# A change to a kernel

A Trainium2 kernel in raw Bass. Each change is traced through the code before it is run; then its result is given, and at the end why.

## The inputs

From the reference program:

~~~python
D_MODEL = 1024
BATCH = 1
SEQ = 256
DEPTH = 2
GRID_W = 64
CTX_LEN = 256
D_FF = 2816
MIX_W = D_MODEL
A_W = MIX_W // 2
B_W = MIX_W - A_W
GMLP_GROUPS = 4
GMLP_CH = A_W // GMLP_GROUPS
GMLP_CHUNK = 128
HGRN_HEADS = 4
HGRN_K = B_W // HGRN_HEADS
HGRN_V = B_W // HGRN_HEADS
HGRN_CHUNK = 64
IN_W = 2 * A_W + 5 * B_W
N_MOD = 9
EPS = 1e-6
POS_THETA = 10000.0
_first_inputs = first_inputs
_narrow_inputs = first_inputs
HEAD_DIM = 128
BLOCK = 128
NEG_INF = -1e30
RET_HEADS = D_MODEL // 256
RET_DK = 128
RET_DV = 256
RET_CHUNK = 128
RET_THETA = 10000.0
SWA_HEADS = D_MODEL // HEAD_DIM
SWA_KV_HEADS = 2
WINDOW = 128
T5_BUCKETS = 32
T5_MAX_DIST = 128
AX_HEADS = D_MODEL // HEAD_DIM
AX_KV_HEADS = 2
AX_THETA = 10000.0
D_FF_2 = 4 * D_MODEL
N_EVEN = (DEPTH + 1) // 2
N_ODD = DEPTH // 2
RET_Q = RET_HEADS * RET_DK
RET_V = RET_HEADS * RET_DV
SWA_Q = SWA_HEADS * HEAD_DIM
SWA_KV = SWA_KV_HEADS * HEAD_DIM
EVEN_IN = 2 * RET_Q + 2 * RET_V + SWA_Q + 2 * SWA_KV
def setup_inputs(seed=0):
    out = dict(first_inputs(seed))
    for name, value in second_inputs(seed + 1).items():
        if name != "x":
            out[name + "_2"] = value
    return out
def setup_inputs(seed=0):
    import zlib
    import numpy as np
    out = dict(_drawn_inputs(seed))
    spreads = {}
    factors = {'norm_mix_2': 3.181,
     'ret_norm_2': 8.0,
     'swa_q_norm_2': 8.0,
     'swa_k_norm_2': 8.0,
     'swa_sink_2': 8.0,
     't5_table_2': 4.087,
     'ax_q_norm_2': 8.0,
     'ax_k_norm_2': 8.0,
     'norm_mlp_2': 3.478}
    for name, (base, spread) in spreads.items():
        noise = np.random.default_rng([zlib.crc32(name.encode()), seed]).standard_normal(out[name].shape)
        drawn = base * np.exp(spread * noise) if base else spread * noise
        out[name] = __import__('jax').numpy.asarray(drawn.astype(out[name].dtype))
    for name, factor in factors.items():
        out[name] = (out[name] * factor).astype(out[name].dtype)
    return out
~~~

## The kernel

This version passes the check below. Parts that the changes do not touch are left out, as marked.

~~~python
from contextlib import ExitStack
import numpy as np
import concourse.bass as bass
from concourse import mybir
from concourse.alu_op_type import AluOpType as ALU
F32 = mybir.dt.float32
F32R = mybir.dt.float32r
U8 = mybir.dt.uint8
ACT = mybir.ActivationFunctionType
AXX = mybir.AxisListType.X
P = 128
D = 1024
KB = D // P
# ... lines 14 to 17 left out
SLOT = KB * 256
EPS = 1e-6
# ... lines 20 to 23 left out
ADA_PER_LAYER = 72
ADA_UNITS = 2 * ADA_PER_LAYER
# ... lines 26 to 28 left out
PRM = {}
# ... lines 30 to 33 left out
    PRM[_name] = _at
    _at += _n
PRM_N = _at
def plan_slots():
    plan, slot, unit, ada = [], 0, 0, ADA_START
    def phase(kind, slots, units, rate=0, **more):
# ... lines 40 to 49 left out
    def ffn(l, which, rate, tokens):
        do_norm(gain=("g_ffn1", "g_ffn2")[which], layer=l, mods=(0 + 6 * which, 1 + 6 * which), tokens=tokens,
                first=(l == 0 and which == 0))
# ... lines 53 to 68 left out
        do_norm(gain="g_mix", layer=l, mods=(3, 4), tokens=both, first=False)
# ... lines 70 to 75 left out
    def do_late_norm(gain, l, final=False):
# ... lines 77 to 88 left out
    for this, after in zip(plan, plan[1:] + [dict(kind=None)]):
# ... lines 90 to 92 left out
    for this in plan:
        if this["kind"] == "norm":
            this["by_stream"] = this["tokens"] == 512 and not this["first"]
    for this, after in zip(plan, plan[1:] + [dict(kind=None)]):
        this["ends_by_stream"] = after.get("by_stream", False)
        after["begins_by_stream"] = this.get("by_stream", False)
    for before, this in zip(plan, plan[1:]):
# ... lines 100 to 103 left out
def shape_constants():
# ... lines 105 to 120 left out
    rows = np.arange(NL // 64).astype(np.float32)[:, None] * freq
    cols = np.arange(64).astype(np.float32)[:, None] * freq
# ... lines 123 to 158 left out
class Tally:
# ... lines 160 to 163 left out
    def skip(self, sem, by=1):
        self.n[id(sem)] = self.at(sem) + by
    def take(self, sem, by=1):
        self.skip(sem, by)
        self.eng.wait_ge(sem, self.at(sem))
def build(nc, T):
    ctx = ExitStack()
    with ctx:
# ... lines 172 to 199 left out
        ADA = place("ADA", [P, KB, 256], F32, aAda)
        RSTD = place("RSTD", [P, 512])
        S2 = place("S2", [P, 2, 512], F32, aT)
# ... lines 203 to 211 left out
        PR = place("PR", [P, PRM_N])
        SC = place("SC", [P, KB, 32], F32, aSmall + 1024)
        MODS = place("MODS", [P, 9, KB, 2])
        MT = place("MT", [P, KB, 2])
# ... lines 216 to 227 left out
        Zada = place("Zada", [P, 7, KB, 256], F32, aZ)
# ... lines 229 to 237 left out
        V, I = Ztm[:, 0], Ztm[:, 3]
# ... lines 239 to 254 left out
        ROWS = place("ROWS", [P, 2, 256])
# ... lines 256 to 277 left out
        def bank(i):
            return PSA[:, i, :]
        scratch = nc.dram_tensor("scratch_bias", (HEADS, P * 513), F32, kind="Internal")
        bounds_rows = nc.dram_tensor("scratch_bounds", (24, P), F32, kind="Internal")
# ... lines 282 to 285 left out
        ada_landed, zada_landed = sem("ada_landed"), [sem(f"zada_landed{i}") for i in range(7)]
        ada_used, rows_copied, ada_done = sem("ada_used"), sem("rows_copied"), sem("ada_done")
        par_landed, sums_landed, x_landed = sem("par_landed"), sem("sums_landed"), sem("x_landed")
# ... lines 289 to 293 left out
        sq_ready, sq_used = sem("sq_ready"), sem("sq_used")
        var_ready, std_ready = sem("var_ready"), sem("std_ready")
# ... lines 296 to 314 left out
        mods_read = sem("mods_read")
# ... lines 316 to 323 left out
        def repeat(eng, n, body, loop=True, first=0):
            if loop and n > first + 1:
                with eng.Fori(first, n) as i:
                    body(i)
            else:
                for i in range(first, n):
                    body(i)
# ... lines 331 to 334 left out
        def cols(ap, m):
            return ap.unsqueeze(2).to_broadcast([P, ap.shape[-1], m])
# ... lines 337 to 346 left out
        def unit_bank(u):
            return (2 * u + 4) % 8
        def late_gain(ph, kb):
            g = PRM[ph["gain"]] + KB * ph["layer"] + kb
            return GG[:, kb:kb + 1] if ph["final"] else PR[:, g:g + 1]
        def token_major(ph, i):
            if ph["kind"] == "w_in":
                return {0: 4, 1: 4, 2: 4, 3: 4 if ph["layer"] == 0 else 2}.get(i // 2, 0)
# ... lines 355 to 360 stand in the diff
        def _(sp):
            sp.dma_start(PR[:], T["params"]).then_inc(par_landed, 16)
            sp.dma_start(SMALL[:, 0:2], T["c_small"][:, 0:2 * P].rearrange("p (a f) -> p a f", a=2)).then_inc(par_landed, 16)
            sp.dma_start(SC[:], T["cond"].rearrange("p (k s) -> p k s", k=KB)).then_inc(par_landed, 16)
            def weight_load(slot, j):
# ... lines 366 to 382 stand in the diff
                sp.dma_start(HOT[:], T["c_hot"]).then_inc(hot_landed, 16)
                sp.dma_start(T5[0:32, :], T["t5"]).then_inc(hot_landed, 16)
                stage(0)
            def stage(l):
                sp.dma_start(WS[:], T["ws"][l]).then_inc(ws_landed, 16)
                sp.dma_start(BS[:], T["bs"][l].partition_broadcast(P).rearrange("p (g t) -> p g t", g=4))\
                    .then_inc(ws_landed, 16)
            def tables():
                sp.wait_ge(bias_stored, 16)
                sp.dma_start(TAB, T["c_tables"].rearrange("p (a t) -> p a t", a=8)).then_inc(tab_landed, 16)
                sp.dma_start(LG[:, 0, :], T["decay"].partition_broadcast(P)).then_inc(tab_landed, 16)
                sp.dma_start(SINK8[:], T["sink"].partition_broadcast(P)).then_inc(bc_landed, 16)
            def bias_table():
                sp.dma_start(SMALL[:, 2:3], T["c_small"][:, 2 * P:3 * P].rearrange("p (a f) -> p a f", a=1)).then_inc(bc_landed, 16)
                sp.dma_start(TB[:], bass.AP(scratch, 127, [[512, P], [513 * P, HEADS], [1, 384]])).then_inc(bias_landed, 16)
            def bounds(ph):
                sp.wait_ge(bounds_stored, 16)
                sp.wait_ge(mm_done, ph["slot"])
                rows = bounds_rows.ap().rearrange("(q n) x -> q (n x)", q=3)
                for q in range(2):
                    sp.dma_start(LBT[:, q], rows[q].partition_broadcast(P).rearrange("p (d x) -> p d x", d=2))\
                        .then_inc(lb_landed, 16)
                sp.dma_start(LBK[:], rows[2].partition_broadcast(P).rearrange("p (d x) -> p d x", d=2)).then_inc(lb_landed, 16)
            def ada_load(g):
                sp.wait_ge(ada_used, g)
                sp.dma_start(ADA[:], T["w_ada"][bass.ds(g, 1)].rearrange("u p f -> p (u f)")
                             .rearrange("p (k c) -> p k c", k=KB)).then_inc(ada_landed, 16)
            for ph in PLAN:
# ... lines 411 to 414 left out
                if "slots" in ph:
                    def body(it, ph=ph, first=False):
                        for j in range(2):
                            slot = it * 2 + (ph["slot"] + j)
                            if behind_mixer(ph) and it == 1 and j == 0:
                                sp.wait_ge(osum_ready, 4 if ph["layer"] == 0 else 6)
                            if not first:
                                sp.wait_ge(lo_ready[0], slot + 1)
                                sp.wait_ge(lo_ready[1], slot + 1)
                                weight_load(slot, j)
                            if ph["kind"] == "w_in" and ph["layer"] == 1 and it == 1 and j == 0:
                                bounds(ph)
                            if behind_mixer(ph) and ph["layer"] == 1 and it == 1 and j == 1:
                                bias_table()
                        if has_ada(ph, it):
                            ada_load(ada_group(ph, it))
# ... lines 431 to 433 left out
                if ph["kind"] == "gate" and ph["layer"] == 0 and ph["mod"] == 8:
                    sp.wait_ge(gate_made, 1)
                    stage(1)
            sp.wait_ge(bank_read[0], END_UNIT + BANK_CREDIT)
            sp.wait_ge(bank_read[1], END_UNIT + BANK_CREDIT)
            sp.dma_start(T["out"].rearrange("(k p) t -> p k t", p=P), X[:, :, 0:NL]).then_inc(out_done, 16)
            sp.wait_ge(out_done, 16)
        @block.tensor
        def _(pe):
# ... lines 443 to 450 left out
            def ada_rows(out, src):
# ... lines 452 to 454 left out
                mm.then_inc(ada_used, 1)
            def ada_columns(col, buf):
                for c in range(2):
                    mm = pe.matmul(MODP[:, bass.ds(col + 2 * c, 2)], ROWS[:, buf, P * c:P * c + P], sel,
                                   start=True, stop=True)
                mm.then_inc(ada_done, 1)
            def ada_turn(ph, it):
                pe.wait_ge(mods_read, n.at(mods_read))
                pe.wait_ge(ada_landed, it * 16 + 16 * (ph["ada"] // 2 - 6))
                ada_rows(ADAR, ADA)
            def ada_finish(ph, it):
                pe.wait_ge(rows_copied, it + (ph["ada"] // 2 + 1))
                ada_columns(it * 4 + 2 * (ph["ada"] % ADA_HELD), 0)
            def fm_slot(slot, par, j, N, src_hi, src_lo, nk=KB, start=True, stop=True, each=None, k0=0):
                for kb in range(k0, nk):
# ... lines 470 to 472 left out
                    for m in range(2):
                        w = slice(P * m, P * m + P)
# ... lines 475 to 477 left out
            def tm_slot(slot, par, j, blocks, rows, each=None):
                per, (h_hi, h_lo) = blocks // 2, rows
                for r in range(per):
                    for kb in range(KB):
                        if r == 0:
                            slot_half(slot, kb)
                            if each is not None:
                                each(kb)
                        for m in range(2):
                            tb = per * m + r
                            t = slice(P * tb, P * tb + P)
                            mm = three(bank(2 * par + m)[:, 256 * r:256 * r + 256], h_hi[:, kb, t], h_lo[:, kb, t],
                                       WH[:, j, kb, :], WL[:, j, kb, :], kb == 0, kb == KB - 1)
                return mm
            def column_sums(out, start=True, stop=True, N=512):
                n.take(sq_ready)
                buf = S2[:, n.squares % 2, 0:N]
                n.squares += 1
# ... lines 496 to 513 stand in the diff
                    if ph["feeds"] and ph["feeds"]["final"]:
                        column_sums(bank(6)[:, 0:ph["tokens"]], kb == 0, kb == KB - 1, ph["tokens"])
            def stream_sums(u):
                for kb in (2 * u, 2 * u + 1):
                    n.take(sq_ready)
                    buf = S2[:, n.squares % 2, :]
                    n.squares += 1
                    for s, t in streams(512):
                        mm = pe.matmul(bank(5 - s)[:, 0:NL], ones, buf[:, t], start=(kb == 0), stop=False)
                    mm.then_inc(sq_used, 1)
            def part_sums(u, s):
                for kb in (2 * u, 2 * u + 1):
                    column_sums(bank(5 - s)[:, 0:NL], False, kb == KB - 1, NL)
            def units_by_stream(ph):
                kin = ph["kin"]
                def part(u, s, ms=(0, 1)):
                    j, t = u % 2, streams(512)[s][1]
                    for m in ms:
                        w = slice(P * m, P * m + P)
# ... lines 533 to 553 left out
            def factor_columns():
                pe.wait_ge(r_ready, n.at(r_ready) + 1)
                n.skip(r_ready)
                for tb in range(2):
                    mm = pe.matmul(bank(5)[:, 2 * tb:2 * tb + 2], RSTD[0:1, P * tb:P * tb + P], ones[0:1, 0:2],
                                   start=True, stop=True)
                mm.then_inc(rcol_mm, 1)
            def weights_phase(ph, normed, before):
                kind, N = ph["kind"], ph["tokens"]
                hbase = n.at(h_ready)
                loop = kind not in ("w_in", "in_even", "in_odd")
                def h_block(kb):
                    pe.wait_ge(h_ready, hbase + kb + 1)
                g_blocks = ph.get("kin", 0) * ph.get("per", 1)
                g_step = 2 if before in ("even", "odd") else 1
                gbase = n.at(gl_ready) - g_blocks // g_step
# ... lines 570 to 580 stand in the diff
                            mm = tm_slot(slot, j, j, tm, rows_of(ph), each)
                        elif kind == "down":
                            g_hi, g_lo = (G2H, G2L) if ph["gate"] is None else (GH, GL)
                            mm = fm_slot(slot, j, j, N, lambda kb: g_hi[:, kb, 0:N], lambda kb: g_lo[:, kb, 0:N],
                                         nk=ph["kin"], each=g_block if j == 0 else None,
                                         k0=4 if behind_mixer(ph) and not 2 * it + j > 1 else 0)
                        else:
                            h_hi, h_lo = rows_of(ph)
                            mm = fm_slot(slot, j, j, N, lambda kb: h_hi[:, kb, 0:N], lambda kb: h_lo[:, kb, 0:N], each=each)
                        mm.then_inc(mm_done, 1)
                        if (ph["squares"] or ph["feeds"]) and 2 * it + j:
                            if ph["ends_by_stream"]:
                                stream_sums(0)
                            else:
                                unit_sums(ph, 2 * it + j - 1)
                        if begins and j == 0:
                            unit_sums(ph["late"]["fed_by"], 3)
                        if ph["late"] and not loop and 2 * it + j == 2:
                            factor_columns()
                        if has_ada(ph, it):
                            (ada_finish if j else ada_turn)(ph, it)
                        if kind == "w_in":
                            spatial_gate(ph, jj)
                        if kind == "in_even":
                            behind_slot(jj)
# ... lines 606 to 638 left out
                def body_of_two_slot_units(it):
                    for v in range(2):
                        pe.wait_ge(bank_read[v], it * 2 + (ph["unit"] + BANK_CREDIT))
                        for j in range(2):
                            mm = fm_slot(it * 4 + (ph["slot"] + 2 * v + j), v, j, NL, lambda kb: G2H[:, 8 * j + kb, :],
                                         lambda kb: G2L[:, 8 * j + kb, :], start=(j == 0), stop=(j == 1),
                                         each=(lambda kb: g_block(8 * j + kb)) if v == 0 else None)
# ... lines 646 to 648 left out
                def units_by_half():
                    ready = n.at(gl_ready) - 8
                    for half in range(2):
                        for u in range(4):
# ... lines 653 to 657 left out
                            for kb in range(KB):
# ... lines 659 to 662 left out
                                for m in range(2):
                                    w = slice(P * m, P * m + P)
# ... lines 665 to 671 left out
                elif kind == "down" and ph["per"] == 2:
                    repeat(pe, ph["slots"] // 4, body_of_two_slot_units, ph is not PLAN[-1] and not ph["feeds"])
                elif ph["late"]:
                    body(0, True)
                    repeat(pe, ph["slots"] // 2, body, loop, first=1)
                elif ph["begins_by_stream"]:
                    pair_by_stream()
                    repeat(pe, ph["slots"] // 2, body, loop, first=1)
# ... lines 680 to 685 stand in the diff
                    n.skip(gl_ready, ph["blocks"])
                if kind == "mlp_up":
                    n.skip(gl_ready, 16)
                if kind == "in_even":
                    n.skip(gl_ready, 8)
            def read_out(ph):
                for p in range(2):
                    pe.wait_ge(bank_read[p], ph["unit"] + BANK_CREDIT)
# ... lines 694 to 858 left out
            def query_sums(i):
# ... lines 860 to 865 left out
                mm.then_inc(sq_used, 1)
# ... lines 867 to 912 left out
            def kept_sums():
                for h in range(4):
# ... lines 915 to 918 left out
                    mm.then_inc(sq_used, 1)
# ... lines 920 to 924 left out
            def attention(ph):
                q0, k0, v0 = 0, 8, 10
                column_sums(bank(0))
                for i in range(4):
# ... lines 929 to 934 left out
                    mm.then_inc(sq_used, 1)
# ... lines 936 to 962 left out
                n.skip(gl_ready, 4)
            def first_rows(g):
                if g == 0:
                    pe.wait_ge(cond_ready, 1)
                if g >= 2:
                    pe.wait_ge(rows_copied, g - 1)
                if g < 7:
                    pe.wait_ge(zada_landed[g], 16)
                else:
                    pe.wait_ge(ada_landed, 16)
# ... lines 973 to 979 stand in the diff
            for i, ph in enumerate(PLAN):
                kind = ph["kind"]
                if kind == "norm":
                    norm(ph)
                elif kind == "mixer":
                    mixer(ph)
                elif kind == "odd":
# ... lines 987 to 996 left out
                elif kind == "gate":
                    n.skip(mods_read)
# ... lines 999 to 1004 left out
        def _(act):
            n = Tally(act)
            def link(ins):
                ins.then_inc(act_chain, 1)
                n.take(act_chain)
            def split_hi(landings, j):
                act.wait_ge(w_landed[j], landings)
                for h in range(2):
                    act.activation(WH[:, j, 4 * h:4 * h + 4, :], RAW[:, j, 4 * h:4 * h + 4, :], ACT.Copy)\
                        .then_inc(hi_ready, 1)
# ... lines 1015 to 1020 left out
            def square(dst_n, src, scale=1.0):
                if n.squares >= 2:
                    act.wait_ge(sq_used, n.squares - 1)
                act.activation(S2[:, n.squares % 2, 0:dst_n], src, ACT.Square, scale=scale).then_inc(sq_ready, 1)
# ... lines 1025 to 1028 left out
            def norm_by_stream(ph):
# ... lines 1030 to 1035 left out
                def root(s):
                    r = RSTD[:, streams(512)[s][1]]
                    n.take(var_ready)
                    act.activation(r, r, ACT.Sqrt).then_inc(std_ready, 1)
                def high(s, kbs):
                    t = streams(512)[s][1]
                    for kb in kbs:
                        n.take(t_ready)
                        act.activation(HH[:, kb, t], T2[:, kb % 2, t], ACT.Identity,
                                       bias=MODS[:, ph["mods"][0], kb, s:s + 1]).then_inc(hh_ready, 1)
# ... lines 1046 to 1051 left out
                after_slot(down, 1, 1, 2)
                high(1, range(3, 7))
                squares(3, 0)
                high(1, range(7, KB))
                root(0)
                high(0, range(KB))
            def norm(ph):
                N = ph["tokens"]
# ... lines 1060 to 1079 stand in the diff
                def body(it):
                    after_slot(ph, it, 0, 2)
                    act.wait_ge(bank_read[1], it * 2 + u0)
                    for m in range(2):
                        act.activation(S2[:, m, 0:N], bank(m)[:, 0:N], ACT.Silu).then_inc(bank_read[0], 1)
                    after_slot(ph, it, 1, 2)
                    for m in range(2):
                        act.wait_ge(bank_read[1], it * 2 + (u0 + m + 1))
                        act.activation(blk(GH, it * 2 + m, slice(0, N)), T2[:, m, 0:N], ACT.Copy).then_inc(gh_ready, 1)
                repeat(act, ph["slots"] // 2, body)
            def late_root(ph):
                n.take(var_ready)
                r = RSTD[:, 0:2 * NL if ph["final"] else NL]
                act.activation(r, r, ACT.Sqrt).then_inc(std_ready, 1)
            def mlp_up(ph):
                before = n.at(dve_to_act)
                def body(it, begins=False):
                    for j in range(2):
                        after_slot(ph, it, j, 2)
                        if begins and j == 0:
                            late_root(ph["late"])
                        c = slice(256 * j, 256 * j + 256)
                        for m in range(2):
                            act.wait_ge(dve_to_act, it * 4 + (before + 1 + 2 * j + m))
                            act.activation(blk(G2H, it * 4 + (2 * j + m), slice(0, NL)), S2[:, m, c], ACT.Square)\
                                .then_inc(gh_ready, 1)
# ... lines 1106 to 1137 left out
            def down(ph):
# ... lines 1139 to 1141 left out
                def body(it):
                    for s in range(2 * ph["per"]):
                        after_slot(ph, it, s, 2 * ph["per"])
                        if ph["squares"] and s % ph["per"] == ph["per"] - 1:
                            v = s // ph["per"]
                            act.wait_ge(bank_read[v], it * 2 + (ph["unit"] + 2 + BANK_CREDIT))
                            for m in range(2):
                                act.wait_ge(sq_used, it * 4 + (sq0 + 2 * v + m - 1))
                                act.activation(S2[:, (sq0 + m) % 2, 0:N], blk(X, it * 4 + (2 * v + m), slice(0, N)), ACT.Square)\
                                    .then_inc(sq_ready, 1)
# ... lines 1152 to 1194 left out
            def behind_slot(ph, i):
# ... lines 1196 to 1199 left out
                def root(x):
                    n.take(dve_to_act)
                    act.activation(x, x, ACT.Sqrt).then_inc(act_to_dve, 1)
# ... lines 1203 to 1271 left out
            def prepare(ph, i):
# ... lines 1273 to 1288 left out
                if i == 8:
                    vs = VS[:, 0:4 * (N // P)]
                    n.take(dve_to_act)
                    act.activation(vs, vs, ACT.Sqrt).then_inc(act_to_dve, 1)
# ... lines 1293 to 1300 left out
            def mixer(ph):
# ... lines 1302 to 1354 left out
                act.activation(VS[:, 0:4 * tbs], VS[:, 0:4 * tbs], ACT.Sqrt).then_inc(std_ready, 1)
# ... lines 1356 to 1369 left out
            def attention(ph):
# ... lines 1371 to 1374 left out
                act.activation(RSTD[:], RSTD[:], ACT.Sqrt).then_inc(act_to_dve, 1)
                n.take(dve_to_act)
                act.activation(QS[:], QS[:], ACT.Sqrt).then_inc(act_to_dve, 1)
# ... lines 1378 to 1418 left out
        def _(pool):
            def split_lo(slot, j):
                pool.wait_ge(hi_ready, slot * 2 + 2)
                for kb in range(4, KB):
                    ins = pool.tensor_tensor(WL[:, j, kb, :], RAW[:, j, kb, :], WH[:, j, kb, :].bitcast(F32), ALU.subtract)
                ins.then_inc(lo_ready[1], 1)
# ... lines 1425 to 1431 left out
        def _(dve):
            n = Tally(dve)
            def link(ins):
                ins.then_inc(dve_chain, 1)
                n.take(dve_chain)
            def split_lo(slot, j):
                dve.wait_ge(hi_ready, slot * 2 + 1)
                dve.tensor_tensor(WL[:, j, 0:4, :], RAW[:, j, 0:4, :], WH[:, j, 0:4, :].bitcast(F32), ALU.subtract)\
                    .then_inc(lo_ready[0], 1)
# ... lines 1441 to 1445 left out
            def rows_copy(ph, it):
                if has_ada(ph, it):
                    g = ada_group(ph, it)
                    dve.wait_ge(ada_used, g + 1)
                    dve.tensor_copy(ROWS[:, 0, :], ADAR).then_inc(rows_copied, 1)
            def rest(out, value, hi):
                return dve.tensor_tensor(out, value, hi.bitcast(F32), ALU.subtract)
            def modulation(l, mod):
                u = ADA_PER_LAYER * l + KB * mod
                held = u % ADA_HELD
                return (MODP[:, 2 * held:2 * held + 2 * KB].rearrange("p (k s) -> p k s", k=KB),
                        cols(PR[:, PRM["b_ada"] + u:PRM["b_ada"] + u + KB], 2))
            def gate(ph):
                dve.wait_ge(ada_done, ph["ada"] // 2)
                v, b = modulation(ph["layer"], ph["mod"])
                link(dve.tensor_tensor(MODS[:, ph["mod"]], v, b, ALU.add))
                if ph["half"]:
                    link(dve.tensor_scalar(MODS[:, ph["mod"]], MODS[:, ph["mod"]], 0.5, None, ALU.mult))
                dve.engine_nop().then_inc(mods_read, 1)
                n.skip(mods_read)
            def inverse_rms(src, dst, width, signal, ready):
                dve.tensor_scalar(dst, src, 1.0 / width, EPS, ALU.mult, ALU.add).then_inc(signal, 1)
                n.take(ready)
                link(dve.reciprocal(dst, dst))
            def norm(ph):
                N, l = ph["tokens"], ph.get("layer", 0)
                mods = ph.get("mods")
                def modulations():
                    dve.wait_ge(ada_done, ph["ada"] // 2)
                    v, b = modulation(l, mods[0])
                    dve.tensor_tensor(MODS[:, mods[0]], v, b, ALU.add)
                    v, b = modulation(l, mods[1])
                    dve.tensor_tensor(MT[:], v, b, ALU.add).then_inc(mods_read, 1)
                    n.take(mods_read)
                    g = PRM[ph["gain"]] + KB * l
                    link(dve.scalar_tensor_tensor(MODS[:, mods[1]], MT[:], 1.0, cols(PR[:, g:g + KB], 2), ALU.add, ALU.mult))
                if ph["by_stream"]:
# ... lines 1483 to 1499 stand in the diff
                    dve.wait_ge(h_ready, hbase)
                def scaled(kb):
                    if kb >= 2:
                        dve.wait_ge(h_ready, hbase + kb - 1)
                    for s, t in streams(N):
                        a = MODS[:, mods[1], kb, s:s + 1]
                        ins = dve.scalar_tensor_tensor(T2[:, kb % 2, t], X[:, kb, t], a, RSTD[:, t], ALU.mult, ALU.mult)
                    ins.then_inc(t_ready, 1)
                def lower(kb):
                    n.take(hh_ready)
                    for s, t in streams(N):
                        ins = dve.scalar_tensor_tensor(HL[:, kb, t], T2[:, kb % 2, t], MODS[:, mods[0], kb, s:s + 1],
# ... lines 1512 to 1523 stand in the diff
                parts, hbase = n.at(part_done), n.at(h_ready)
                def evict(u, s):
                    t, b = streams(512)[s][1], bank(2 * (1 - s) + u % 2)
                    for m in range(2):
                        kb = 2 * u + m
                        ins = dve.scalar_tensor_tensor(X[:, kb, t], b[:, NL * m:NL * m + NL], MODS[:, down["gate"], kb, s:s + 1],
                                                       X[:, kb, t], ALU.mult, ALU.add)
                    ins.then_inc(bank_read[1 - s], 1)
                def mean(s, sums):
                    n.take(sq_used, sums)
                    dve.tensor_scalar(RSTD[:, streams(512)[s][1]], bank(5 - s)[:, 0:NL], 1.0 / D, EPS, ALU.mult, ALU.add)\
                        .then_inc(var_ready, 1)
                def inverse(s):
                    n.take(std_ready)
                    r = RSTD[:, streams(512)[s][1]]
                    link(dve.reciprocal(r, r))
                def scaled(s, kb):
# ... lines 1541 to 1543 left out
                    dve.scalar_tensor_tensor(T2[:, kb % 2, t], X[:, kb, t], MODS[:, scale, kb, s:s + 1], RSTD[:, t],
                                             ALU.mult, ALU.mult).then_inc(t_ready, 1)
                def lower(s, kb):
                    t = streams(512)[s][1]
                    n.take(hh_ready)
                    dve.scalar_tensor_tensor(HL[:, kb, t], T2[:, kb % 2, t], MODS[:, shift, kb, s:s + 1],
                                             HH[:, kb, t].bitcast(F32), ALU.add, ALU.subtract).then_inc(h_ready, 1)
# ... lines 1551 to 1581 left out
            def setup(ph):
# ... lines 1583 to 1602 left out
                dve.tensor_tensor(log_rest, log_rest, p0, ALU.add).then_inc(lbc_ready, 1)
# ... lines 1604 to 1610 left out
            def ffn_up(ph):
                N = ph["tokens"]
                u0, g0, l0 = ph["unit"] + BANK_CREDIT, n.at(gh_ready), n.at(gl_ready)
                def body(it):
                    after_slot(ph, it, 0, 2)
                    rows_copy(ph, it)
                    after_slot(ph, it, 1, 2)
                    dve.wait_ge(gl_ready, it * 2 + l0)
                    dve.wait_ge(mm_done, it * 2 + (ph["slot"] + 2))
                    for m in range(2):
                        dve.wait_ge(bank_read[0], it * 2 + (u0 + m + 1))
                        dve.tensor_tensor(T2[:, m, 0:N], S2[:, m, 0:N], bank(2 + m)[:, 0:N], ALU.mult)\
                            .then_inc(bank_read[1], 1)
                    for m in range(2):
                        dve.wait_ge(gh_ready, it * 2 + (g0 + m + 1))
                        rest(blk(GL, it * 2 + m, slice(0, N)), T2[:, m, 0:N], blk(GH, it * 2 + m, slice(0, N)))\
                            .then_inc(gl_ready, 1)
# ... lines 1628 to 1630 left out
            def late_mean(ph):
                n.take(sq_used, 2 * KB if ph["final"] else KB)
                r = RSTD[:, 0:NL]
                if ph["final"]:
# ... lines 1635 to 1637 left out
                    dve.scalar_tensor_tensor(r, r1, EPS, r, ALU.mult, ALU.add).then_inc(var_ready, 1)
                else:
                    dve.tensor_scalar(r, bank(4)[:, 0:NL], 1.0 / D, EPS, ALU.mult, ALU.add).then_inc(var_ready, 1)
            def late_inverse(ph):
                n.take(std_ready)
                r = RSTD[:, 0:NL]
                dve.reciprocal(r, r).then_inc(r_ready, 1)
                n.take(r_ready)
            def mlp_up(ph):
# ... lines 1647 to 1650 left out
                def body(it, begins=False):
                    for j in range(2):
                        after_slot(ph, it, j, 2)
                        if begins and j == 0:
                            late_inverse(late)
                        c = slice(256 * j, 256 * j + 256)
                        dve.wait_ge(mm_done, it * 2 + (ph["slot"] + j + 1))
                        for m in range(2):
                            dve.wait_ge(gh_ready, it * 4 + (g0 + 2 * j + m - 3))
                            dve.wait_ge(gl_ready, it * 4 + (l0 + 2 * j + m - 3))
                            dve.scalar_tensor_tensor(S2[:, m, c], bank(2 * j + m)[:, 0:NL], 0.0, RSTD[:, 0:NL],
                                                     ALU.max, ALU.mult).then_inc(bank_read[j], 1)
                        for m in range(2):
                            dve.wait_ge(bank_read[j], it * 2 + (u0 + m + 1))
                            dve.tensor_tensor(T2[:, m, c], S2[:, m, c], S2[:, m, c], ALU.mult).then_inc(dve_to_act, 1)
                        for m in range(2):
                            b = it * 4 + (2 * j + m)
                            dve.wait_ge(gh_ready, it * 4 + (g0 + 2 * j + m + 1))
                            rest(blk(G2L, b, slice(0, NL)), T2[:, m, c], blk(G2H, b, slice(0, NL))).then_inc(gl_ready, 1)
# ... lines 1670 to 1705 left out
            def down(ph):
# ... lines 1707 to 1709 left out
                def body(it):
                    for v in range(2):
                        for s in range(per):
                            after_slot(ph, it, per * v + s, 2 * per)
                        if v == 0:
                            rows_copy(ph, it)
                        dve.wait_ge(mm_done, it * (2 * per) + (ph["slot"] + per * v + per))
                        for m in range(2):
                            for s, t in streams(N):
                                x = blk(X, it * 4 + (2 * v + m), t)
                                if ph["gate"] is None:
                                    ins = dve.tensor_tensor(x, bank(2 * v + m)[:, t], x, ALU.add)
                                else:
                                    a = MODS[:, ph["gate"], bass.ds(it * 4 + (2 * v + m), 1), s:s + 1]\
                                        .rearrange("p a s -> p (a s)")
                                    ins = dve.scalar_tensor_tensor(x, bank(2 * v + m)[:, t], a, x, ALU.mult, ALU.add)
                            ins.then_inc(bank_read[v], 1)
# ... lines 1727 to 1764 left out
            def behind_slot(i):
# ... lines 1766 to 1782 left out
                def softened(half):
# ... lines 1784 to 1787 left out
                    dve.tensor_tensor(s16[:, c, :], s16[:, c, :], cols(SM[:, 4, c], NL), ALU.mult).then_inc(soft_ready, 1)
# ... lines 1789 to 1794 left out
                def rope(part):
# ... lines 1796 to 1799 left out
                    dve.tensor_tensor(z, z, rot, ALU.add).then_inc(rope_ready, 1)
                if i == 2:
                    gain = PRM["g_swa"]
# ... lines 1803 to 1806 left out
                elif i == 3:
                    n.take(sq_used)
                    dve.tensor_scalar(KRMS[:], bank(6), 1.0 / P, EPS, ALU.mult, ALU.add).then_inc(dve_to_act, 1)
# ... lines 1810 to 1814 left out
                elif i == 5:
                    n.take(sq_used, 4)
                    dve.tensor_scalar(QS[:], bank(7)[:, 0:32:2], 1.0 / P, EPS, ALU.mult, ALU.add).then_inc(dve_to_act, 1)
# ... lines 1818 to 1844 left out
                elif i == 16:
                    n.take(sq_used, 4)
                    dve.tensor_scalar(RRS[:].rearrange("p h t -> p (h t)"), PSA[:, 4:6, :].rearrange("p a t -> p (a t)"),
                                      1.0 / (2 * P), EPS, ALU.mult, ALU.add).then_inc(dve_to_act, 1)
# ... lines 1849 to 1892 left out
            def prepare(ph, i):
# ... lines 1894 to 1919 left out
                if i == 8:
# ... lines 1921 to 1927 left out
                    dve.tensor_tensor(v3, v3, cols(vs, P), ALU.mult).then_inc(dve_to_pe, 1)
# ... lines 1929 to 1951 left out
            def mixer(ph):
# ... lines 1953 to 2051 left out
                for h in range(4):
                    dve.tensor_tensor(DIAG[:, h, 0:N].rearrange("p (b t) -> p b t", b=tbs), bc(ident, tbs),
                                      cols(VS[:, h:4 * tbs:4], P), ALU.mult).then_inc(dve_to_pe, 1)
# ... lines 2055 to 2074 left out
            def rope(blocks, rot, c, s):
# ... lines 2076 to 2080 left out
                dve.tensor_tensor(z, z, rot[:], ALU.add).then_inc(dve_to_pe, 1)
            def attention(ph):
                q0, g0, gain = 0, 0, PRM["g_ax"]
# ... lines 2084 to 2090 left out
                dve.tensor_scalar(QS[:], bank(1)[:, 0:32:2], 1.0 / P, EPS, ALU.mult, ALU.add).then_inc(dve_to_act, 1)
# ... lines 2092 to 2104 left out
                for half in range(2):
# ... lines 2106 to 2108 left out
                    dve.tensor_tensor(s16[:, c, :], s16[:, c, :], cols(SM[:, 4, c], NL), ALU.mult).then_inc(dve_to_pe, 1)
# ... lines 2110 to 2127 left out
            dve.tensor_tensor(x4[:, 4:8], x4[:, 4:8], POS[:, 16:272].rearrange("p (k c) -> p k c", k=4).unsqueeze(2)
                              .to_broadcast([P, 4, 4, 64]), ALU.add).then_inc(x_ready, 1)
# ... lines 2130 to 2138 left out
def kernel(**inputs):
# ... lines 2140 to 2142 left out
    def slots(w, cols, k0=0, k1=None):
# ... lines 2144 to 2186 left out
    w_ada = a["w_ada"].reshape(2, KB, P, ADA_PER_LAYER // 2, 256).transpose(0, 3, 2, 1, 4).reshape(ADA_UNITS // 2, P, SLOT)
# ... lines 2188 to 2191 left out
    sel = (np.arange(P)[:, None] % 32 == np.arange(2)).astype(np.float32)
# ... lines 2193 to 2208 left out
    T = {k[3:]: nc.dram_tensor(k, v.shape, mybir.dt.from_np(v.dtype), kind="ExternalInput").ap() for k, v in arrays.items()}
    T["out"] = nc.dram_tensor("out_0", (D, NL), F32, kind="ExternalOutput").ap()
# ... lines 2211 to 2213 left out
~~~

## The check

Each version is built for the chip and then run in the instruction-level simulator with its race detector on. The run must end, and the outputs must be finite and agree with the reference within bounds. A version can fail by a data race, a semaphore race, a deadlock, NaN or inf, wrong values, a read of memory that it has not written, or a refusal by the build. The simulator fills memory that was never written with NaN and refuses most reads of bytes that still belong to an earlier tile.

## Change 1, to the kernel above

~~~diff
--- before.py
+++ after.py
@@ -355,6 +355,7 @@
             if ph["kind"] == "in_even":
                 return 2 if i == 5 or 10 <= i < 14 else 0
             return 2 if ph["kind"] == "in_odd" and i == 5 else 0
+        FIRST_GROUPS = (0, 4, 1, 5, 2, 6, 3, 7)
         CHAIN = [(0, 2, 3, False), (1, 3, 2, False), (0, 3, 0, True), (1, 2, 1, True), (0, 0, 1, True), (1, 1, 0, True)]
         PIECES = [(d, tb) for d, tb, _, _ in CHAIN] + [(1, 0), (0, 1)]
         @block.sync
@@ -366,17 +367,16 @@
                 sp.dma_start(RAW[:, j], T["weights"][bass.ds(slot, 1)].rearrange("u p f -> p (u f)")
                              .rearrange("p (k c) -> p k c", k=KB)).then_inc(w_landed[j], 16)
             def first_ada(i):
-                sp.dma_start(Zada[:, i], T["w_ada"][i].rearrange("p (k c) -> p k c", k=KB)).then_inc(zada_landed[i], 16)
-            first_ada(0)
+                sp.dma_start(Zada[:, i], T["w_ada"][FIRST_GROUPS[i]].rearrange("p (k c) -> p k c", k=KB)).then_inc(zada_landed[i], 16)
             sp.dma_start(POS[:], T["c_pos"]).then_inc(x_landed, 16)
             sp.dma_start(X[:, :, 0:NL], T["x"].rearrange("(k p) t -> p k t", p=P)).then_inc(x_landed, 16)
-            first_ada(1)
             sp.dma_start(X[:, :, NL:2 * NL], T["ctx"].rearrange("(k p) t -> p k t", p=P)).then_inc(x_landed, 16)
-            for i in range(2, 7):
+            for i in range(7):
                 first_ada(i)
-                if i > 4:
-                    weight_load(i - 5, i - 5)
-            sp.dma_start(ADA[:], T["w_ada"][7].rearrange("p (k c) -> p k c", k=KB)).then_inc(ada_landed, 16)
+                if i == 4:
+                    weight_load(0, 0)
+            sp.dma_start(ADA[:], T["w_ada"][FIRST_GROUPS[7]].rearrange("p (k c) -> p k c", k=KB)).then_inc(ada_landed, 16)
+            weight_load(1, 1)
             def setup_loads():
                 sp.wait_ge(t5_ready, 1)
                 sp.dma_start(SUMS[:], T["c_sums"]).then_inc(sums_landed, 16)
@@ -496,18 +496,13 @@
                 pe.matmul(out, ones, buf, start=start, stop=stop).then_inc(sq_used, 1)
             def norm(ph):
                 N = ph["tokens"]
-                early = 0 if ph["first"] else KB if ph["by_stream"] else 6
+                early = KB if ph["by_stream"] or ph["first"] else 6
                 if ph["first"]:
-                    first_rows(0)
+                    first_norm(N)
                 for kb in range(early, KB):
                     column_sums(bank(4)[:, 0:N], kb == 0, kb == KB - 1, N)
                 if ph.get("mods"):
-                    if ph["first"]:
-                        for g in range(1, 8):
-                            first_rows(g)
-                            first_columns(g - 1)
-                        first_columns(7)
-                    n.skip(mods_read)
+                    n.skip(mods_read, 4 if ph["first"] else 1)
             def unit_sums(ph, u):
                 for kb in (2 * u, 2 * u + 1):
                     column_sums(bank(4)[:, 0:ph["tokens"]], kb == 0, bool(ph["feeds"]) and kb == KB - 1, ph["tokens"])
@@ -570,11 +565,15 @@
                 def g_block(kb):
                     if kb % g_step == 0:
                         pe.wait_ge(gl_ready, gbase + kb // g_step + 1)
-                def body(it, begins=False):
+                def body(it, begins=False, first=False):
                     for j in range(2):
                         slot = it * 2 + (ph["slot"] + j)
                         pe.wait_ge(bank_read[j], it * 2 + (ph["unit"] + BANK_CREDIT))
                         each = h_block if normed and j == 0 else None
+                        if ph["slot"] == 0 and j == 0 and first:
+                            def each(kb):
+                                inside_first_slot(kb)
+                                h_block(kb)
                         jj = j if loop else 2 * it + j
                         tm = 0 if loop else token_major(ph, jj)
                         if tm:
@@ -680,6 +679,9 @@
                 elif ph["ends_by_stream"]:
                     body(0)
                     units_by_stream(ph)
+                elif ph["slot"] == 0:
+                    body(0, first=True)
+                    repeat(pe, ph["slots"] // 2, body, loop, first=1)
                 else:
                     repeat(pe, ph["slots"] // 2, body, loop and not ph["squares"] and not ph["feeds"] and not behind_mixer(ph))
                 if kind == "ffn_up":
@@ -973,7 +975,29 @@
                 ada_rows(bank(5 + g % 2)[:, 0:256], Zada[:, g] if g < 7 else ADA)
             def first_columns(g):
                 pe.wait_ge(rows_copied, g + 1)
-                ada_columns(4 * g, g % 2)
+                if g % 2 == 0 and g:
+                    pe.wait_ge(mods_read, g // 2)
+                ada_columns(4 * FIRST_GROUPS[g], g % 2)
+            def first_norm(N):
+                for kb in range(KB):
+                    column_sums(bank(4)[:, 0:N], kb == 0, kb == KB - 1, N)
+                    if kb == 3:
+                        first_rows(0)
+                first_rows(1)
+                for g in range(2, 6):
+                    first_columns(g - 2)
+                    first_rows(g)
+            def inside_first_slot(kb):
+                if kb == 1:
+                    first_columns(4)
+                    first_columns(5)
+                elif kb == 2:
+                    first_rows(6)
+                elif kb == 3:
+                    first_rows(7)
+                    first_columns(6)
+                elif kb == 4:
+                    first_columns(7)
             n.skip(gl_ready, GL_CREDIT)
             sel = PR[:, PRM["sel"]:PRM["sel"] + 2]
             pe.wait_ge(par_landed, 48)
@@ -1060,20 +1084,20 @@
                 if ph["by_stream"]:
                     return norm_by_stream(ph)
                 if ph["first"]:
+                    act.activation(RSTD[:, 0:1], PR[:, PRM["sel"]:PRM["sel"] + 1], ACT.Sqrt)
                     n.take(x_ready)
                     for kb in range(KB):
                         square(N, X[:, kb, 0:N])
                 n.take(var_ready)
                 act.activation(RSTD[:, 0:N], RSTD[:, 0:N], ACT.Sqrt).then_inc(std_ready, 1)
-                if ph["first"]:
-                    split_hi(16, 0)
-                    split_hi(16, 1)
                 for kb in range(KB):
                     n.take(t_ready)
                     for s, t in streams(N):
                         ins = act.activation(HH[:, kb, t], T2[:, kb % 2, t], ACT.Identity,
                                              bias=MODS[:, ph["mods"][0], kb, s:s + 1])
                     ins.then_inc(hh_ready, 1)
+                    if ph["first"] and kb in (0, KB - 1):
+                        split_hi(16, kb % 2)
             def ffn_up(ph):
                 N = ph["tokens"]
                 u0 = ph["unit"] + BANK_CREDIT
@@ -1483,17 +1507,34 @@
                     return norm_by_stream(ph, modulations)
                 if mods and not ph["first"]:
                     modulations()
-                n.take(sq_used, KB)
-                inverse_rms(bank(4)[:, 0:N], RSTD[:, 0:N], D, var_ready, std_ready)
+                def rows(g):
+                    dve.wait_ge(ada_used, g + 1)
+                    if g >= 2:
+                        dve.wait_ge(ada_done, g - 1)
+                    dve.tensor_copy(ROWS[:, g % 2, :], bank(5 + g % 2)[:, 0:256]).then_inc(rows_copied, 1)
+                def modulations_of(p):
+                    k = slice(2 * p, 2 * p + 2)
+                    dve.wait_ge(ada_done, 2 * p + 2)
+                    v, b = modulation(l, mods[0])
+                    dve.tensor_tensor(MODS[:, mods[0], k], v[:, k], b[:, k], ALU.add)
+                    v, b = modulation(l, mods[1])
+                    dve.tensor_tensor(MT[:, k], v[:, k], b[:, k], ALU.add).then_inc(mods_read, 1)
+                    n.take(mods_read)
+                    g = PRM[ph["gain"]] + KB * l + 2 * p
+                    link(dve.scalar_tensor_tensor(MODS[:, mods[1], k], MT[:, k], 1.0, cols(PR[:, g:g + 2], 2), ALU.add, ALU.mult))
                 if ph["first"]:
-                    for g in range(8):
-                        dve.wait_ge(ada_used, g + 1)
-                        if g >= 2:
-                            dve.wait_ge(ada_done, g - 1)
-                        dve.tensor_copy(ROWS[:, g % 2, :], bank(5 + g % 2)[:, 0:256]).then_inc(rows_copied, 1)
-                        if g in (3, 7):
-                            split_lo(g // 4, g // 4)
-                    modulations()
+                    rows(0)
+                    n.take(sq_used, KB)
+                    dve.tensor_scalar(RSTD[:, 0:N], bank(4)[:, 0:N], 1.0 / D, EPS, ALU.mult, ALU.add).then_inc(var_ready, 1)
+                    rows(1)
+                    rows(2)
+                    modulations_of(0)
+                    n.take(std_ready)
+                    link(dve.reciprocal(RSTD[:, 0:N], RSTD[:, 0:N]))
+                    rows(3)
+                else:
+                    n.take(sq_used, KB)
+                    inverse_rms(bank(4)[:, 0:N], RSTD[:, 0:N], D, var_ready, std_ready)
                 hbase = n.at(h_ready)
                 dve.wait_ge(gl_ready, n.at(gl_ready))
                 if hbase:
@@ -1512,12 +1553,24 @@
                                                        HH[:, kb, t].bitcast(F32), ALU.add, ALU.subtract)
                     ins.then_inc(h_ready, 1)
                 scaled(0)
+                if ph["first"]:
+                    rows(4)
+                    modulations_of(1)
                 for kb in range(KB):
+                    if ph["first"] and kb in (3, 5):
+                        modulations_of((kb + 1) // 2)
                     if kb + 1 < KB:
                         scaled(kb + 1)
                     lower(kb)
+                    if ph["first"]:
+                        if kb == 0:
+                            rows(5)
+                            split_lo(0, 0)
+                        elif kb in (2, 4):
+                            rows(5 + kb // 2)
                 n.skip(h_ready, KB)
                 if ph["first"]:
+                    split_lo(1, 1)
                     dve.memset(T5[32:33, :], 1.0).then_inc(t5_ready, 1)
             def norm_by_stream(ph, modulations):
                 down, shift, scale = ph["fed_by"], ph["mods"][0], ph["mods"][1]
~~~

### Trace

1. The hunks, in order.
 - `FIRST_GROUPS = (0, 4, 1, 5, 2, 6, 3, 7)`: new order of the first eight `w_ada` groups.
 - SP loads: x first, then `Zada[0..6]`, `RAW[0]`, `ADA`, `RAW[1]`; semaphores `x_landed`, `zada_landed`, `ada_landed`, `w_landed`.
 - PE `norm`: calls `first_norm(N)` and skips `mods_read` by 4.
 - PE `body`: `first` flag; `each` also calls `inside_first_slot`.
 - PE dispatch: slot 0 gets `body(0, first=True)`, then a loop from 1.
 - PE `first_columns`: waits on `mods_read`, writes MODP column `4 * FIRST_GROUPS[g]`. New `first_norm` and `inside_first_slot` use banks 4, 5, 6 and MODP.
 - ACT: early Sqrt into `RSTD[:, 0:1]`; `split_hi` moves to after kb 0 and kb 7.
 - DVE: `rows(g)` and `modulations_of(p)` are spread through the norm; `split_lo` moves.

2. Do group and column agree? Each group is 256 wide, so two 128-unit columns. `ada_columns` writes at col and col+2, that is four MODP columns. Position 0 is group 0 (columns 0..3) and position 1 is group 4 (16..19). `modulation(l, 0)` reads from column 0 with 2 per kb, so kb 0,1 are columns 0..3. Mod 1 has u=8, starting at column 16, so kb 0,1 are 16..19. Pair p uses positions 2p and 2p+1, groups p and 4+p, kb 2p and 2p+1. That matches `k = slice(2 * p, 2 * p + 2)`. The gain offset `+ 2 * p` with width 2 gives shape [P,2,2] throughout. The last position is group 7 in `ADA`, as loaded.

3. Can PE and DVE wait on each other before the first slot?
 - PE: sums 0..3, rows 0, sums 4..7, rows 1. Columns 0 and rows 2 need `rows_copied` 1. Columns 1 and rows 3 need 2. Columns 2 needs `rows_copied` 3 and `mods_read` 1; rows 4 needs 3. Columns 3 and rows 5 need 4.
 - DVE: `rows(0)` (`ada_used` 1), `sq_used` 8, `rows(1)`, `rows(2)` (`ada_used` 3, `ada_done` 1), then `modulations_of(0)` with `ada_done` 2. Columns 1 supplies it from `rows_copied` 2, so `mods_read` becomes 1. `rows(3)` needs `ada_used` 4 and `ada_done` 2, both met. After `scaled(0)`, `rows(4)` needs `ada_used` 5 and `ada_done` 3, which `mods_read` 1 released. `modulations_of(1)` needs `ada_done` 4; columns 3 has `rows_copied` 4. No cycle so far.

4. The first slot, where PE also needs h blocks.
 - DVE kb 0: `scaled(1)`, `lower(0)` gives h 1, `rows(5)` needs `ada_used` 6 and `ada_done` 4, both met; `split_lo(0, 0)` needs `hi_ready` 1, which ACT gives after its kb 0.
 - PE kb 0 needs h 1. PE kb 1: columns 4 needs `rows_copied` 5 and `mods_read` 2, columns 5 needs 6, then h 2. DVE kb 1 gives h 2.
 - PE kb 2: rows 6 needs 5. DVE kb 2: `scaled(3)` uses MODS kb 3 from pair 1; h 3; `rows(6)` needs `ada_used` 7 and `ada_done` 5, both met.
 - DVE kb 3: `modulations_of(2)` needs `ada_done` 6, already there from PE kb 1, and it precedes `scaled(4)`. h 4.
 - PE kb 3: rows 7 needs 6, columns 6 needs `rows_copied` 7 and `mods_read` 3. DVE kb 4 gives h 5, and `rows(7)` needs `ada_used` 8, from PE kb 3 after h 3.
 - PE kb 4: columns 7 needs 8. DVE kb 5: `modulations_of(3)` needs `ada_done` 8, reachable with h 4 and WL's upper half from POOL, which needs only `hi_ready` 2. `scaled(6)` follows. Every wait is met; nothing circular exists.

5. Where is `each` called in `fm_slot`? Lines 470 to 472 are left out; `tm_slot` prints `slot_half` then `each(kb)` ahead of the matmuls. Under either order within a kb the chain of step 4 holds, since `lo_ready[1]` does not depend on later h blocks.

6. MODP bank: PE writes against DVE reads. The Trainium skill, on PSUM, makes overlapping accesses to one bank and quadrant a collision whatever the columns. Reads of pair p lie between `ada_done` 2p+2 and `mods_read` p+1. The next PE write is columns 2p+2, guarded by `pe.wait_ge(mods_read, g // 2)` = p+1: 1, 2, 3 for g = 2, 4, 6. The second read is the one that carries `mods_read`. After pair 3, `ada_turn` waits for `n.at(mods_read)` = 4, which is why the skip is 4. DVE takes four too, so later gates and norms agree.

7. Banks 5 and 6. `first_rows(g)` waits for `rows_copied` g-1, so the copy of g-2 from the same bank has ended. Bank 4 is read after `sq_used` 8 with no PE writer. Slot 0 writes banks 0 and 1. Starting a group elsewhere clears bits only in that other bank, so the open groups keep their partial sums. MODP's own bank is not printed, but it cannot share 5 or 6 without colliding with the old overlap of columns and row copies.

8. ROWS. `rows(g)` overwrites buffer g%2 after `ada_done` g-1, columns g-2. The later `rows_copy` waits for `ada_used` 9, behind columns 7 in PE order; `ada_finish` waits for `rows_copied` 9.

9. Do HH or HL overwrite Zada groups that are now read later? Placement is left out. Zada shares `aZ` with the Z buffers, which `w_in` fills while it still reads HH and HL, so those are apart. G writes and setup loads follow `mm_done` or `t5_ready`; `t5_ready` comes after pair 3's `ada_done` 8, hence after every Zada read. ACT leaves the norm only after kb 7, behind the same point.

10. The early ACT Sqrt reads PR. Is PR landed? The ACT wait is not printed. PE held `cond_ready` before its first sum in the old code, and the third square waits for `sq_used` 1, so whatever raises `cond_ready` could not sit on ACT behind the norm. Silu of `SC` is ScalarE work and would need `par_landed` 48, the full count for all three shared loads; this stays an inference. `sel` holds 0 and 1, so the root is finite. DVE overwrites RSTD after `sq_used` 8, behind later ACT squares on a strict FIFO engine.

11. Splits and SP. `kb % 2` gives 0 for kb 0 and 1 for kb 7. `split_lo(1, 1)` waits for `hi_ready` 3, raised after ACT's kb 7. Both loads are issued without waits. `ada_load(8)` waits for `ada_used` 8, raised at PE kb 3, needing nothing further from SP. `ada_turn` at it 0 wants `ada_landed` 32: the first load plus this one.

12. T2 reuse: `scaled(kb)` waits for h kb-1, unchanged. ACT reads MODS of its kb after `t_ready`, while DVE writes only other kb.

13. Forecast: no fault found. The riskiest new access is DVE reading part of MODP while PE has further columns to write; `pe.wait_ge(mods_read, g // 2)` closes it. What remains is the unprinted ACT wait for PR and the unprinted placements. A pass is expected.

Verdict before the run: it passes the check (chance of passing: 85 in 100).

### Result

The version passed the check. It also gave the right result on a Trainium2 chip.

## Why change 1 passed

A near version failed with a data race:

~~~text
RaceCondition: Single-core race (core 0)
WRITE(S2_61) without proper synchronization with prior op WRITE(POS_63) that updates x_landed to 16, but this WRITE only waited on x_landed >= 0. The prior op is SDMA packets on HWDGE queue of SP (qSPDynamicHW) engines 0,1,2,3,4,5,6,7,8,9,10,11,12,13,14,15 (#3 on engine 0).
Prior Instruction I-134 :  SP DMACopy out=[dt.float32@POS_63_set:[[272, 128], [1, 272]]] in=[dt.float32@in_c_pos_set:[[272, 128], [1, 272]]] queue=qSPDynamicHW mode=Copy oob_is_err=True cce_op=AluOpType.bypass single_packet=False ant_dge_precooked=True  update:S[x_landed]+=16
[cut]
~~~

From that version to this one:

~~~diff
--- before.py
+++ after.py
@@ -1085,5 +1085,5 @@
                     return norm_by_stream(ph)
                 if ph["first"]:
-                    act.activation(S2[:, 0, 0:1], PR[:, PRM["sel"]:PRM["sel"] + 1], ACT.Sqrt)
+                    act.activation(RSTD[:, 0:1], PR[:, PRM["sel"]:PRM["sel"] + 1], ACT.Sqrt)
                     n.take(x_ready)
                     for kb in range(KB):
~~~

The place most easily broken is the new ACT instruction ahead of `n.take(x_ready)`: `act.activation(RSTD[:, 0:1], PR[...], ACT.Sqrt)`. Its result is discarded, so its danger is its destination. At that point ACT has not taken `x_ready`, and SP's input DMAs may still be landing.

The near version wrote `S2[:, 0, 0:1]`. The message says that write waited only on `x_landed >= 0`, while I-134, the DMA into POS, raises `x_landed` to 16. So S2 and POS share bytes: S2 is placed at `aT`; POS's placement is not printed. The squares also write S2 but stand behind `x_ready`, which DVE raises after adding POS into X. That protected S2 before the change.

`RSTD` is placed without a shared address, and the two runs differ only in this destination. Its next writer is DVE's `tensor_scalar(RSTD[:, 0:N], ...)` after `n.take(sq_used, KB)`. Those eight sums need ACT squares issued behind the early Sqrt, and the real mean overwrites column 0.

The rule is in the message: a write needs proper synchronization with the DMA that wrote the bytes, as the squares here have through `x_ready`. The Trainium skill agrees that only a DMA's full semaphore count shows its data landed. Harm of the S2 form on a chip: not run.

The trace in hindsight. The forecast was right. One detail of step 1 is false: it lists the SP loads as x, `Zada[0..6]`, `RAW[0]`, `ADA`, `RAW[1]`, but the diff issues POS before x and `weight_load(0, 0)` after `Zada[4]`, ahead of `Zada[5]` and `Zada[6]`. No wait count rests on that order. Step 10 decided the case only in part: it argued that PR has landed and noted that `DVE overwrites RSTD after sq_used 8`, but never asked whether the early write's destination shares bytes with a DMA in flight, which is what the near version got wrong. Step 13 named MODP as the riskiest access instead; its guard, `mods_read` 1, 2, 3 for g = 2, 4, 6, recounts correctly, as does the wait chain of steps 3 and 4. Steps 5, 7, 9 and 10 rested on left-out lines or inference (the order in `fm_slot`, MODP's bank, Zada's neighbours, ACT's wait for PR). The passing run supports all four for the simulator, and the chip's right result shows no harm there.

To carry over. When a change adds a throwaway instruction ahead of an engine's first data wait, check its destination as well as its source: find which buffers share those bytes and whether a DMA into any of them can still be in flight.
